# A change to a kernel

A Trainium2 kernel in raw Bass. Each change is traced through the code before it is run; then its result is given, and at the end why.

## The inputs

From the reference program:

~~~python
D_MODEL = 1024
BATCH = 1
SEQ = 256
DEPTH = 2
DEC_BATCH = 8
DEC_SEQ = 4
PAST_LEN = 1024
PAGE_SIZE = 128
N_AB = (DEPTH + 1) // 2
N_C = DEPTH // 2
MLA_HEADS = 8
Q_LORA = 384
KV_LORA = 256
NOPE_DIM = 64
ROPE_DIM = 32
QK_DIM = NOPE_DIM + ROPE_DIM
V_DIM = 64
ROPE_THETA = 10000.0
Q_BLOCK = 128
GLA_HEADS = 4
GLA_DK = 128
GLA_DV = 128
GLA_GATE_RANK = 16
GLA_TAU = 16.0
GLA_CHUNK = 64
S5_GROUP = 16
S5_GROUPS = D_MODEL // S5_GROUP
S5_STATE = 64
DT_MIN = 0.001
DT_MAX = 0.1
D_FF = 4 * D_MODEL
PLE_DIM = 256
EPS = 1e-6
IN_SPLITS = (Q_LORA, KV_LORA, ROPE_DIM, GLA_HEADS * GLA_DK, GLA_HEADS * GLA_DK,
             GLA_HEADS * GLA_DV, GLA_GATE_RANK, GLA_HEADS * GLA_DV)
IN_AB = sum(IN_SPLITS)
MIX_AB = MLA_HEADS * V_DIM + GLA_HEADS * GLA_DV
kernel_name = 'mla_gla_s5_hybrid_step'
~~~

The reference program's inputs, by name, type and shape:

~~~text
x_prompt: float32 [1, 256, 1024]
x_sample: float32 [8, 4, 1024]
cache_ckv: float32 [1, 80, 128, 256]
cache_kpe: float32 [1, 80, 128, 32]
state_gla: float32 [1, 8, 4, 128, 128]
state_s5_re: float32 [1, 8, 64, 64]
state_s5_im: float32 [1, 8, 64, 64]
page_table: int32 [8, 8]
p_prompt: float32 [2, 1, 256, 256]
p_sample: float32 [2, 8, 4, 256]
g_norm_ab: float32 [1, 1024]
w_in_ab: float32 [1, 1024, 2736]
g_qlat: float32 [1, 384]
w_uq: float32 [1, 384, 768]
g_kvlat: float32 [1, 256]
w_ukv: float32 [1, 256, 1024]
g_qh: float32 [1, 96]
g_kh: float32 [1, 96]
w_gla_a2: float32 [1, 16, 512]
b_gla_a: float32 [1, 512]
g_gla_o: float32 [1, 128]
w_out_ab: float32 [1, 1024, 1024]
g_norm_c: float32 [1, 1024]
s5_a_re: float32 [1, 64, 64]
s5_a_im: float32 [1, 64, 64]
s5_log_dt: float32 [1, 64]
s5_b_re: float32 [1, 64, 64, 16]
s5_b_im: float32 [1, 64, 64, 16]
s5_c_re: float32 [1, 64, 16, 64]
s5_c_im: float32 [1, 64, 16, 64]
s5_d: float32 [1, 1024]
w_glu: float32 [1, 1024, 2048]
g_norm_mlp: float32 [2, 1024]
w_up: float32 [2, 1024, 4096]
w_down: float32 [2, 4096, 1024]
g_norm_ple: float32 [2, 1024]
w_ple_gate: float32 [2, 1024, 1024]
w_ple_proj: float32 [2, 256, 1024]
~~~

## The kernel

This version passes the check below. Parts that the changes do not touch are left out, as marked.

~~~python
from contextlib import ExitStack
import numpy as np
import concourse.bass as bass
from concourse import mybir
F32 = mybir.dt.float32
F32R = mybir.dt.float32r
I32 = mybir.dt.int32
ALU = mybir.AluOpType
ACT = mybir.ActivationFunctionType
AX = mybir.AxisListType
P = 128
D, DB = 1024, 8
TP, NS, TS = 256, 8, 4
# ... lines 14 to 17 left out
QB, KB = 3, 2
PAGE, NPG, POOL = 128, 8, 80
NG = NS * NPG // 4
NP = NS * NPG // 2
# ... lines 22 to 27 left out
SB = 32
J = TP // TS + NS
# ... lines 30 to 55 left out
    at, out = 0, {}
# ... lines 57 to 70 left out
S5A, NS5 = lay([("Bre", SB * 128), ("Bim", SB * 128), ("Cre", SB * 5 * 32), ("Cim", SB * 5 * 32), ("room", 512), ("toep", SB * 128),
# ... lines 72 to 93 left out
def plan():
# ... lines 95 to 184 left out
    pairs(30, NP)
# ... lines 186 to 237 left out
def program(nc, ins, outs):
    g = plan()
    ctx = ExitStack()
    with ctx:
        sb = lambda name, n, dt=F32: ctx.enter_context(nc.sbuf_tensor(name, [P, n], dt))
        sem = lambda name: ctx.enter_context(nc.semaphore(name))
# ... lines 244 to 283 left out
        nT, pT, hT, sq, arena = (whole[n] for n in ("nT", "pT", "hT", "sq", "arena"))
# ... lines 285 to 326 left out
        S = ab("S", k=NPG, b=NS, c=32)
# ... lines 328 to 336 left out
        def value_page(n):
            if n < EARLY:
                return early_slots[n // 7][:, n % 7]
            if n < EARLY + SLOTS:
                return cpages[:, n - EARLY]
            return late_slots[:, n - EARLY - SLOTS] if n < NS * NPG - 1 else last_slot
# ... lines 343 to 366 left out
        at = kto
# ... lines 368 to 401 left out
        Bre, Bim = s5("Bre", s=SB, i=4, c=32), s5("Bim", s=SB, i=4, c=32)
        Cre, Cim = s5("Cre", s=SB, i=5, c=32), s5("Cim", s=SB, i=5, c=32)
        toep = s5("toep", s=SB, i=4, c=32)
        a2 = s5("a2", f=FB, t=T)
        to0, a20, b0 = S5A["toep"][0], S5A["a2"][0], S5A["Bre"][0]
        braw = [view(arena, to0 + 512 * i, 512, s=SB, c=16) for i in range(2)]
        craw = [view(arena, to0 + 1024 + 512 * i, 512, s=SB, c=16) for i in range(2)]
        cur = [view(arena, to0 + 2048 + 512 * i, 512, s=SB, c=16) for i in range(2)]
        t16 = [view(arena, to0 + 3072 + 512 * i, 512, s=SB, c=16) for i in range(2)]
# ... lines 411 to 451 left out
        ustk = view(arena, a20, SB * J, s=SB, j=J)
        to = a20 + SB * J
        rcos, rsin, mag = (view(arena, to + SB * JP * i, SB * JP, s=SB, j=JP) for i in range(3))
        rt = [view(arena, to + SB * JP * 2 + 1024 * i, 1024) for i in range(2)]
        vs0 = to + 3 * SB * JP
        vs = view(arena, vs0, 512, r=2, s=SB, b=NS)
        fin0 = vs0 + 512
        fin = view(arena, fin0, 64, r=2, s=SB)
        X = view(arena, b0, 2 * SB * 128, r=2, s=SB, j=128)
        x0v = view(pT, 0, 512, r=2, s=SB, b=NS)
        z = view(const, P, 512, r=2, s=4, j=JP)
        assert CONST["ident"][0] == 0 and CONST["perm"][0] >= P + 512
        zs = [view(const, CONST["perm"][0] + 512 * i, 512, r=2, s=4, j=JP) for i in range(2)]
        wfin = view(const, CONST["perm"][0] + 1024, 64, r=2, s=SB)
        assert CONST["perm"][0] + 1088 <= CONST["page4"][0]
        zt = view(tmp, 0, 512, r=2, s=4, j=JP)
        pq = [view(sq, 512 * i, 512, r=2, s=4, j=JP) for i in range(2)]
        g_rows = view(arena, a20 + FB * T - 512, 512, s=SB, c=16)
        diag_d = view(arena, a20, 1024, s=SB, c=32)
        rsi = rs[:, 0:J]
        xt = view(sq, 0, 1024, o=2, r=2, s=SB, b=NS)
        coef = s5("coef")
        cf = lambda i: coef[:, 32 * i:32 * (i + 1)]
        def sems(names):
            return [sem(n) for n in names.split()]
        (const_in, params_in, w_in, lin_in, p_in0, p_in1, kpe_in, kpe_more_in, table_in, wukT_in, s5raw_in, x0_in, out_done) = sems("const_in params_in w_in lin_in p_in0 p_in1 kpe_in kpe_more_in table_in wukT_in s5raw_in x0_in  out_done")
        main_ready, side_ready, sumsq_step, atto_half = sems("main_ready side_ready sumsq_step atto_half")
        dve_step, act_step = sems("dve_step act_step")
        (ones_set, gr_gate, ga_one, value_ones, qbd_zero, s5_zero, toep_zero, sq_ready, n_ready, cqn_ready, ckvn_ready, kpeg_ready, kpe_squared, kper_ready, qh_ready, kh_ready,
         qbd_ready, qpe_ready, negmax_ready, p_exp, p_ready, softplus_ready, lg_ready, diff_ready, decay_ready, gla_ready,
         vmask_ready, gmix_ready, ckpe_squared, ckpe_scaled, ckpe_ready, m_ready, diag_ready, p_all, states_ready, ksum_ready, ssq_ready, kfactor_ready,
         gate_exp, h_gated, s5_exp, s5_sin, s5_lambda, s5_angle, b_power, c_power, b_copied, c_copied, pow_done, x_start, scan_ready,
         hi_ready, unit_split, n_hi, n_split, a_hi, a_split, p_hi, p_split, gate_ready, pool_step, rotation_ready, turned_back, d_ready, x_ready, samples_in, wfin_ready, x_again, glu_first, squares_added, a_squared, first_hi, piece_split, first_in, latent_factor, gate_scaled, q_hi, q_placed, wuk_hi_ready, wuk_split, page_hi, page_split, first_split) = sems(
            "ones_set gr_gate ga_one value_ones qbd_zero s5_zero toep_zero sq_ready n_ready cqn_ready ckvn_ready kpeg_ready kpe_squared kper_ready qh_ready kh_ready "
            "qbd_ready qpe_ready negmax_ready p_exp p_ready softplus_ready lg_ready diff_ready decay_ready gla_ready "
            "vmask_ready gmix_ready ckpe_squared ckpe_scaled ckpe_ready m_ready diag_ready p_all states_ready ksum_ready ssq_ready kfactor_ready "
            "gate_exp h_gated s5_exp s5_sin s5_lambda s5_angle b_power c_power b_copied c_copied pow_done x_start scan_ready "
            "hi_ready unit_split n_hi n_split a_hi a_split p_hi p_split gate_ready pool_step rotation_ready turned_back d_ready x_ready samples_in wfin_ready x_again glu_first squares_added a_squared first_hi piece_split first_in latent_factor gate_scaled q_hi q_placed wuk_hi_ready wuk_split page_hi page_split first_split")
        unit_in = [sem(f"unit_in{i}") for i in range(RING)]
        s0_in = [sem(f"s0_in{i}") for i in range(GH)]
        s0_out = [sem(f"s0_out{i}") for i in range(GH)]
        crossed_ready = sem("crossed_ready")
        page_in = [sem(f"page_in{i}") for i in range(4)]
        x_in = [sem(f"x_in{i}") for i in range(2)]
        table2_in = sem("table2_in")
        y_out = sem("y_out")
        values_early = sem("values_early")
        values_first = [sem(f"values_first{i}") for i in range(2)]
        values_second = [sem(f"values_second{i}") for i in range(2)]
        half_pages = NS * NPG // 2
        first_pages = range(EARLY, half_pages)
        second_pages = range(half_pages, NS * NPG)
        first_dealt = first_pages[:8], first_pages[8:]
        second_dealt = second_pages[:18], second_pages[18:]
        evacuated = [sem(f"evacuated{i}") for i in range(8)]
        block = ctx.enter_context(nc.Block())
        def result(eng, name):
            kind, bank, n = g.of[name][:3]
            eng.wait_ge(main_ready if kind == "main" else side_ready, n)
            return PS[bank]
        def bank_of(name):
            return evacuated[g.of[name][1]]
        def copied(eng, name, n=None):
            _, bank, _, before, readers = g.of[name]
            eng.wait_ge(evacuated[bank], before + (readers if n is None else n))
        def unit_done(u):
            n = UNITS[u]
            last = {"cq01": "cq1", "cq2kv0": "ckv0", "kv1x": "kpe"}.get(n)
            if last is None:
                if n[:2] in ("gq", "gk", "gr"):
                    last = (n[:2], 2 * int(n[2]) + 1)
                elif n[:2] == "gv":
                    last = ("gv", int(n[2]), 2)
                elif n[:3] == "out":
                    last = ("out", 2 * int(n[3:]) + 1)
                elif n[:2] == "up":
                    last = ("up", int(n[2]), 2 * int(n[4:]) + 1)
                elif n[:5] == "down0":
                    last = ("down", 0, 2 * (int(n[6:]) % 4) + 1, int(n[6:]) // 4)
                elif n[:4] == "down":
                    last = ("down", int(n[4]), int(n[6:]) // 2)
                elif n[:4] == "proj":
                    last = ("proj", int(n[4]), 7)
                elif n[:4] == "gate":
                    last = ("gate", int(n[4]), 2 * int(n[6:]) + 1)
                else:
                    last = ("glu_g", int(n[3:]))
            return g.of[last][2]
        def kpe_pages(eng, page, i, done):
            for j in range(4):
# ... lines 542 to 548 stand in the diff
        def each_block(i, j=None):
            bl = blocks_of(i, j)
            return range(bl.start, bl.stop, bl.step)
        @block.sync
        def _(sp):
            half = DB * T // 2
            for i in range(2):
                sp.dma_start(hT[:, half * i:half * i + half], ins["x"][:, half * i:half * i + half]).then_inc(x_in[i], 16)
                if i == 0:
                    sp.dma_start(par[:, :], ins["param"]).then_inc(params_in, 16)
                lo = UNIT // 2 * i
                sp.dma_start(ring[0][:, lo:lo + UNIT // 2], ins["stream"][0][:, lo:lo + UNIT // 2]).then_inc(unit_in[0] if i else first_in, 16)
            def weights(lo, hi):
                for u in range(lo, hi):
                    if U["out2"] <= u <= U["up0_0"]:
                        sp.wait_ge(main_ready, g.of["ol0"][2])
                    elif u >= RING:
                        sp.wait_ge(main_ready, unit_done(u - RING))
                    sp.dma_start(ring[u % RING][:, :], ins["stream"][u]).then_inc(unit_in[u % RING], 16)
            def page(n):
                return sp.value_load(table2[0:1, n:n + 1], min_val=0, max_val=POOL - 1)
            def page_pairs(lo, hi):
                for p in range(lo, hi):
                    if p >= 4:
                        sp.wait_ge(side_ready, g.of[("kb", p - 4)][2])
                    for j in range(2):
                        sp.dma_start(pages[:, p % 4, j].rearrange("p k n -> p (k n)"),
                                     ins["ckvT"][bass.ds(page(2 * p + j), 1)].rearrange("o p n -> (o p) n")).then_inc(page_in[p % 4], 16)
            first = U["out2"]
            weights(1, RING)
            sp.dma_start(const[:, :], ins["const"]).then_inc(const_in, 16)
            sp.dma_start(table2[0:1, :], ins["table"]).then_inc(table2_in, 16)
            sp.wait_ge(table2_in, 16)
            for u in range(RING, first):
                weights(u, u + 1)
# ... lines 584 to 597 stand in the diff
            sp.dma_start(hT[:, :], ins["x_by_step"]).then_inc(x_again, 16)
            weights(first + 1, len(UNITS))
            for lo, hi in ((0, 2), (2, 4), (4, 6), (6, 7), (7, 8)):
                sp.wait_ge(h_gated, 16 + hi)
                sp.dma_start(outs["y"][:, lo * T:hi * T], hT[:, lo * T:hi * T]).then_inc(y_out, 16)
            sp.wait_ge(y_out, 16 * 5)
        @block.gpsimd
        def _(pool):
            for i, v in enumerate((1.0 / 1024, 1.0 / 96, 1.0 / 128, 1.0)):
                pool.memset(ones[:, i * P:(i + 1) * P], v).then_inc(ones_set, 1)
            pool.memset(eps[:, :], EPS).then_inc(ones_set, 1)
            pool.memset(ga[0:32, :], 1.0).then_inc(ga_one, 1)
            pool.memset(ctok[:, 256:257], 1.0).then_inc(value_ones, 1)
            pool.memset(ab("qbd"), 0.0).then_inc(qbd_zero, 1)
            pool.memset(ab("qpe"), 0.0).then_inc(qbd_zero, 1)
            pool.dma_start(table[0:1, :], ins["table"]).then_inc(table_in, 16)
            pool.wait_ge(table_in, 16)
            def page(n):
                return pool.value_load(table[0:1, n:n + 1], min_val=0, max_val=POOL - 1)
            for i in range(POOL_GROUPS):
                kpe_pages(pool, page, i, kpe_in)
            pool.dma_start(arena[:, 0:AB["cqn"][0]], ins["wu"]).then_inc(w_in, 16)
            pool.dma_start(arena[:, So + 1024:So + 2048], ins["wukT"]).then_inc(wukT_in, 16)
            pool.dma_start(lin[0:17, :], ins["lin"]).then_inc(lin_in, 16)
            pool.dma_start(pT[:, :], ins["p"][0]).then_inc(p_in0, 16)
            pool.wait_ge(ckvn_ready, 1)
            pool.dma_start(outs["ckv"], ab("ckvn")).then_inc(out_done, 16)
            copied(pool, "kpe")
            pool.dma_start(outs["kpe"], kpen[64:96, :]).then_inc(out_done, 16)
            for p in range(AHEAD):
                pool.wait_ge(page_hi, p + 1)
                pool.tensor_tensor(pages_lo[:, p % 4].rearrange("p j k n -> p (j k n)"), pages[:, p % 4].rearrange("p j k n -> p (j k n)"),
                                   as_whole(pages_hi[:, p % 4].rearrange("p j k n -> p (j k n)")), ALU.subtract).then_inc(first_split, 1)
            pool.wait_ge(main_ready, g.of[("k", H - 1)][2])
            pool.wait_ge(wuk_hi_ready, 2)
            for cols in (slice(32, 288), slice(320, WUK)):
                pool.tensor_tensor(wuk_lo[:, :, cols], wuk[:, :, cols], as_whole(wuk_hi[:, :, cols]), ALU.subtract).then_inc(wuk_split, 1)
# ... lines 635 to 640 stand in the diff
                    pool.wait_ge(gla_ready, 2)
                pool.dma_start(s0[h].rearrange("p b v -> p (b v)"), ins["s0"][h]).then_inc(s0_in[h], 16)
            for h in range(GH):
                copied(pool, ("gs", h, 1))
            for h in range(GH):
                pool.dma_start(outs["gla_p"][h], st[:, h, 3]).then_inc(out_done, 16)
            for h in (1, 3):
                for i, c in su_turns(h):
                    copied(pool, ("su", i, c))
                for i in (h - 1, h):
                    pool.dma_start(outs["gla_s"][i], s0[i].rearrange("p b v -> p (b v)")).then_inc(s0_out[i], 16)
# ... lines 652 to 661 stand in the diff
                pool.wait_ge(s0_out[i], 16)
            for i, n in enumerate(("b_re", "b_im")):
                pool.dma_start(arena[:, to0 + 512 * i:to0 + 512 * i + 512], ins[n]).then_inc(s5raw_in, 16)
            for i, n in enumerate(("c_re", "c_im")):
                pool.dma_start(arena[:, to0 + 1024 + 512 * i:to0 + 1536 + 512 * i], ins[n]).then_inc(s5raw_in, 16)
            pool.dma_start(arena[:, a20 + FB * T - 512:a20 + FB * T], ins["g_rows"]).then_inc(s5raw_in, 16)
            c0 = S5A["Cre"][0]
            pool.memset(arena[:, b0:c0], 0.0).then_inc(s5_zero, 1)
            pool.wait_ge(main_ready, g.of[("down", 0, 7, 2)][2])
            rows = view(arena, c0, 2 * SB * 5 * 32, n=2 * SB * 5, c=32)
# ... lines 672 to 679 stand in the diff
            def link(ins):
                step[0] += 1
                ins.then_inc(pool_step, 1)
                pool.wait_ge(pool_step, step[0])
            tt = lambda o, x, y, op: link(pool.tensor_tensor(o, x, y, op))
            small = [rt[i][:, 0:32] for i in range(2)]
            def squared(out, x):
                tt(small[0], x[0], x[0], ALU.mult)
                tt(small[1], x[1], x[1], ALU.mult)
                tt(out[0], small[0], small[1], ALU.subtract)
                tt(small[0], x[0], x[1], ALU.mult)
                tt(out[1], small[0], small[0], ALU.add)
            power = [(cf(0), cf(1)), (cf(2), cf(3))]
            squared(power[0], (cf(6), cf(5)))
            squared(power[1], power[0])
            for _ in range(2):
                tt(cf(4), cf(4), cf(4), ALU.mult)
            link(pool.memset(rcos[:, :, 0:1], 1.0))
# ... lines 698 to 703 stand in the diff
                    tt(a, rcos[:, :, 0:n], cr, ALU.mult)
                    tt(b, rsin[:, :, 0:n], ci, ALU.mult)
                    tt(out[:, :, n:2 * n], a, b, op)
                n *= 2
                if n < JP:
                    squared(power[1 - at], power[at])
                at = 1 - at
            for half in range(2):
                sixteen = slice(16 * half, 16 * half + 16)
                link(pool.tensor_copy(mag[:, sixteen].rearrange("p (q b) j -> p b q j", q=4),
                                      bc(cf(4)[:, sixteen].rearrange("p (b q) -> p b q", q=4).unsqueeze(3), [P, 4, 4, JP])))
            pool.memset(mag[:, :, 0:1], 0.0).then_inc(rotation_ready, 1)
            pool.wait_ge(main_ready, g.of[("proj", 0, 7)][2])
            pool.dma_start(pT[:, 0:512], ins["x0"]).then_inc(x0_in, 16)
            pool.wait_ge(states_ready, 1)
            pool.dma_start(outs["s5_p"], arena[:, fin0:fin0 + 64]).then_inc(out_done, 16)
            pool.dma_start(outs["s5_s"], arena[:, vs0:vs0 + 512]).then_inc(out_done, 16)
            pool.dma_start(pT[:, :], ins["p"][1]).then_inc(p_in1, 16)
            pool.wait_ge(out_done, 16 * (2 + GH + 2))
        @block.tensor
        def _(pe):
            def bank(name):
                _, b, _, before, _ = g.of[name]
                if before:
                    pe.wait_ge(evacuated[b], before)
                return PS[b]
            def ready(ins, name):
                ins.then_inc(main_ready if g.of[name][0] == "main" else side_ready, 1)
            def unit(name):
                u = U[name]
                pe.wait_ge(unit_in[u % RING], 16 * (u // RING + 1))
                return ring[u % RING]
            def sumsq_part(k, b):
                ps = bank(("ss", k)) if b == 0 else PS[g.of[("ss", k)][1]]
                pe.wait_ge(sq_ready, 8 * k + b + 1)
                if k == 3:
                    for t in range(TS):
                        mm = pe.matmul(ps[32 * t:32 * t + 32, 0:J], o1024[:, 0:32], sq3[:, b % 4, J * t:J * t + J], start=b == 0, stop=b == DB - 1,
                                       skip_group_check=True)
                else:
                    mm = pe.matmul(ps[:, 0:T], o1024, sq3[:, b % 4], start=b == 0, stop=b == DB - 1)
                if b == DB - 1:
                    ready(mm, ("ss", k))
                else:
                    mm.then_inc(sumsq_step, 1)
            def sumsq_of_two(k):
                ps = bank(("ss", k))
                pe.wait_ge(squares_added, 3 * LATE.index(k) + 3)
                pe.matmul(ps[:, 0:T], o1024, sq3[:, 0], start=True, stop=False)
                ready(pe.matmul(ps[:, 0:T], o1024, sq3[:, 1], start=False, stop=True), ("ss", k))
            def split_unit(name):
                u = U[name]
                v = SPLITS.index(u)
                pe.wait_ge(unit_split, v + 1)
                return hi_part(v), lo_parts[u % RING]
            def project_split(name, w, col, width, rhs, wait=None, blocks=DB, last=True, first=True):
                ps = bank(name) if first else PS[g.of[name][1]]
                which = range(blocks) if isinstance(blocks, int) else blocks
                wh, wl = (x[:, 0:which.stop * width].rearrange("p (k n) -> p k n", n=width) for x in w)
                for k in which:
                    if wait:
                        wait(k)
                    xh, xl = rhs(k)
                    pe.matmul(ps[:, 0:T], wh[:, k, col:col + P], xh, start=first and k == which[0], stop=False)
                    pe.matmul(ps[:, 0:T], wh[:, k, col:col + P], xl, start=False, stop=False)
                    mm = pe.matmul(ps[:, 0:T], wl[:, k, col:col + P], xh, start=False, stop=last and k == which[-1])
                if last:
                    ready(mm, name)
            nsplit = lambda k: (nhi[:, k], nlo[:, k])
            up1_split = lambda k: (nhi[:, k], up1_lo[:, k])
            up_split = lambda k: (up_nhi[:, k], up_lo[:, k])
            in_split = lambda k: (in_nhi[:, k], nlo[:, k])
            def split_wait(k):
                return lambda b: pe.wait_ge(n_split, 8 * k + b + 1)
            def up_first_units(L, rhs, use):
                for last in range(2):
                    for u in range(2):
                        w = split_unit(f"up{L}_{u}")
                        for c in range(2):
                            project_split(("up", L, 2 * u + c), w, P * c, 256, rhs, split_wait(use) if u == c == 0 else None,
# ... lines 784 to 786 left out
            def project(name, w, col, m, width, rhs, wait=None, base=0, off=0, blocks=DB, last=True, first=True):
                ps = bank(name) if first else PS[g.of[name][1]]
                which = range(blocks) if isinstance(blocks, int) else blocks
# ... lines 790 to 821 left out
            for name, first, n in (("cqss", 0, QB), ("ckvss", QB, KB)):
                ps = bank(name)
                for i in range(n):
                    copied(pe, f"cq{i}" if first == 0 else f"ckv{i}")
# ... lines 826 to 1085 left out
            def weighted_values(c):
# ... lines 1087 to 1091 left out
                for i in range(2):
                    if c == 0:
                        pe.wait_ge(values_first[i], 16 * len(first_dealt[i]))
                    else:
                        pe.wait_ge(values_second[i], 16 * len(second_dealt[i]))
                ps = bank(f"ol{c}")
                pe.matmul(ps[:, 0:257], snf[0:TN, P * c:P * c + P], ctok[0:TN, :], start=True, stop=False, skip_group_check=True)
                for kk in range(NPG):
                    for b in range(4 * c, 4 * c + 4):
                        at, n = 32 * (b - 4 * c), NPG * b + kk
                        mm = pe.matmul(ps[at:at + 32, 0:257], S[:, kk, b], value_page(n), start=False, stop=kk == NPG - 1 and b == 4 * c + 3,
# ... lines 1103 to 1114 left out
            pairs(30, NP)
# ... lines 1116 to 1155 left out
                            w = split_unit(f"down{L}_{2 * i + half}")
                            project_split(("down", L, i), w, 0, P, lambda k: (a2hi[:, 16 * half + k], a2lo[:, 16 * half + k]),
                                          (lambda k: pe.wait_ge(a_split, FB + 16 * half + k + 1)) if i == 0 else None,
                                          blocks=16, first=half == 0, last=half == 1)
                    return
                up_first_units(0, up_split, 1)
                for kind, c, i in BLOCKS0[4:]:
                    if i % 2 == 0:
                        w = split_unit(f"{kind}0_{4 * c + i // 2}")
                    if kind == "up":
                        project_split(name0(kind, c, i), w, P * (i % 2), 256, up_split)
                    else:
                        project_split(name0(kind, c, i), w, P * (i % 2), 256, lambda k: (half_hi[c % 2][:, k], half_lo[c % 2][:, k]),
                                      (lambda k: pe.wait_ge(a_split, 8 * c + k + 1)) if i == 0 else None)
            def lag_products(first):
                pe.wait_ge(b_copied, 16)
                pe.wait_ge(c_copied, 20)
                pe.wait_ge(s5_zero, 3)
                banks = [bank(("G", first + k)) for k in range(4)]
                for s in range(4):
                    for bm, cm in ((Bre, Cre), (Bim, Cim)):
                        for k in range(4):
                            blk = 4 * (first + k) + s
                            pe.matmul(banks[k][32 * k:32 * k + 32, P * s:P * s + P], bm[:, blk, 3], cm[:, blk, 0:4].rearrange("p i c -> p (i c)"),
                                      start=s == 0 and bm is Bre, stop=False, skip_group_check=True)
                if first == 0:
                    pe.wait_ge(d_ready, 2)
                for s in range(4):
                    for k in range(4):
                        mm = pe.matmul(banks[k][32 * k:32 * k + 32, P * s:P * s + 32], ident[0:32, 0:32], diag_d[0:32, 4 * (first + k) + s],
                                       start=False, stop=s == 3, skip_group_check=True)
                        if s == 3:
                            ready(mm, ("G", first + k))
            def b_turned(i):
                ps = bank(("BT", i))
                bm = (Bre, Bim)[i % 2]
                for s in range(4):
                    mm = pe.transpose(ps[:, P * s:P * s + P], bm[:, 4 * (i // 2) + s].rearrange("p i c -> p (i c)"), ident)
                ready(mm, ("BT", i))
            def shifted(i):
                ps = bank(("u", i))
                b = 4 * (i // 4)
                pe.wait_ge(h_gated, b + 4)
                for t in range(TS):
                    mm = pe.matmul(ps[32 * t:32 * t + 32, 0:4 * J], ident[:, 32 * (i % 4):32 * (i % 4) + 32],
                                   h3[:, b:b + 4, J * t:J * t + J], start=True, stop=True, skip_group_check=True)
                ready(mm, ("u", i))
            def ple(L):
                if L == 1:
                    wp = split_unit(f"proj{L}")
                    pe.wait_ge(p_split, 1)
                    w = split_unit(f"gate{L}_0")
                    project_split(("proj", L, 0), wp, 0, D, lambda k: (phi[:, k], plo[:, k]), blocks=2)
                    project_split(("gate", L, 0), w, 0, 256, nsplit, split_wait(4), blocks=range(7), last=False)
                    sumsq_of_two(5)
                    project_split(("gate", L, 0), w, 0, 256, nsplit, split_wait(4), blocks=range(7, 8), first=False)
                    for i in range(1, 8):
                        project_split(("proj", L, i), wp, P * i, D, lambda k: (phi[:, k], plo[:, k]), blocks=2)
                        if i and i % 2 == 0:
                            w = split_unit(f"gate{L}_{i // 2}")
                        project_split(("gate", L, i), w, P * (i % 2), 256, nsplit)
                    return
                pe.wait_ge(p_in0, 16)
                wp = unit(f"proj{L}")
                for i in range(8):
                    project(("proj", L, i), wp, P * i, P, D, lambda k: p3[:, k], blocks=2)
                    if i % 2 == 0:
                        w = unit(f"gate{L}_{i // 2}")
                    project(("gate", L, i), w, P * (i % 2), P, 256, nk, norm_wait(0) if i == 0 else None)
                    if i == 0:
                        sumsq_of_two(2)
                    if 2 <= i <= 3:
                        lag_products(4 * i - 8)
                    for n in turns(i):
                        b_turned(n)
                    if i >= 2:
                        sumsq_part(3, i - 2)
            mlp(0)
            ple(0)
            sumsq_part(3, 6)
# ... lines 1236 to 1246 stand in the diff
            for i in range(9, 12):
                copied(pe, ("BT", i))
            for i in range(8):
                copied(pe, ("G", i))
            keep_busy(bank(("v5", 0))[:, 0:T], 1)
            def inputs(i, j):
                copied(pe, ("u", i))
                ps = bank(("v5", 2 * i + j))
                for n, blk in enumerate(each_block(i, j)):
                    for r, bm in enumerate((Bre, Bim)):
                        mm = pe.matmul(ps[:, (2 * n + r) * J:(2 * n + r) * J + J], bm[:, blk].rearrange("p i c -> p (i c)"), ustk[:, blk],
                                       start=n == 0 and r == 0, stop=n == 1 and r == 1, skip_group_check=True)
                ready(mm, ("v5", 2 * i + j))
            def outputs(i):
                ps = bank(("y5", i))
                for n, blk in enumerate(each_block(i)):
                    pe.matmul(ps[:, J * n:J * n + J], toep[:, blk].rearrange("p i c -> p (i c)"), ustk[:, blk],
                              start=n == 0, stop=False, skip_group_check=True)
                if i >= 5:
                    keep_busy(bank(("y5", i + 1) if i < 7 else ("glu_a", 0))[:, 0:T], 3)
                pe.wait_ge(samples_in, i + 1)
                pe.wait_ge(turned_back, i + 1)
                for n, blk in enumerate(each_block(i)):
                    o = ps[:, J * n + 1:J * n + J]
                    pe.matmul(o, Cre[:, blk, 1:5].rearrange("p i c -> p (i c)"), X[:, 0, blk, 1:J], start=False, stop=False, skip_group_check=True)
                    mm = pe.matmul(o, Cim[:, blk, 1:5].rearrange("p i c -> p (i c)"), X[:, 1, blk, 1:J], start=False, stop=n == 3, skip_group_check=True)
                ready(mm, ("y5", i))
            for i in range(-3, 8):
                if i + 3 == 4:
                    for n in range(12, 16):
                        copied(pe, ("BT", n))
                if i + 3 < 8:
                    inputs(i + 3, 0)
                    inputs(i + 3, 1)
                if i + 6 < 8:
                    shifted(i + 6)
                if i >= 0:
                    outputs(i)
            glu_split = lambda k: (glu_nhi[:, k], nlo[:, k])
            def glu_pieces(i, lo, hi, wait=None):
                w = hi_part(SPLITS.index(U[f"glu{i}"])), lo_parts[U[f"glu{i}"] % RING]
                for name, col in (("glu_a", 0), ("glu_g", P)):
                    project_split((name, i), w, col, 256, glu_split, wait, blocks=range(lo, hi), last=hi == DB, first=lo == 0)
            pe.wait_ge(glu_first, 1)
            glu_pieces(0, 0, 4, split_wait(2))
            split_unit("glu0")
            glu_pieces(0, 4, 8, split_wait(2))
            for i in range(1, 8):
                split_unit(f"glu{i}")
                glu_pieces(i, 0, 8)
            mlp(1)
            ple(1)
        @block.scalar
        def _(act):
            step = [0]
            def link(ins):
                step[0] += 1
                ins.then_inc(act_step, 1)
                act.wait_ge(act_step, step[0])
            def squares(k):
                for b in range(DB):
                    square(k, b)
            def h_final(k, b):
                if k == 0:
                    act.wait_ge(x_in[b // 4], 16)
                elif k in (1, 2, 5):
                    copied(act, ("out", b) if k == 1 else down_done(k // 3, b))
                else:
                    act.wait_ge(h_gated, 8 * (k - 3) + b + 1)
            def square(k, b):
                h_final(k, b)
                slot = b % 4
                if k in LATE and b >= 4:
                    act.wait_ge(squares_added, 3 * LATE.index(k) + b // 2 - 1)
                    slot = 2 + b % 2
                elif b >= 4:
                    act.wait_ge(sumsq_step, b - 3)
                act.activation(sq3[:, slot], h3[:, b], ACT.Square).then_inc(sq_ready, 1)
            def gained_hi(k, b, gain, to=nhi):
                h_final(k, b)
# ... lines 1327 to 1422 left out
            def squared_keys(lo, hi):
                for p in range(lo, hi):
# ... lines 1425 to 1433 left out
                    if p + AHEAD < NP:
# ... lines 1435 to 1511 left out
            squared_keys(30, NP)
# ... lines 1513 to 1574 left out
            act.wait_ge(s5_zero, 1)
# ... lines 1576 to 1586 left out
            def c_copies(e):
                act.wait_ge(c_power, e + 1)
                src = craw if e == 0 else (cur, braw)[e % 2]
                for r, dst in enumerate((Cre, Cim)):
                    for half in range(2):
                        lo = 64 * half
                        act.activation(dst[lo:lo + 64, :, e, 16 * half:16 * half + 16], src[r][lo:lo + 64], ACT.Copy,
                                       scale=1.0 if r == 0 else -1.0).then_inc(c_copied, 1)
# ... lines 1595 to 1608 left out
            def turned_b_and_square(i):
# ... lines 1610 to 1616 left out
                if i == 3:
                    act.wait_ge(toep_zero, 1)
# ... lines 1619 to 1697 left out
        def _(dve):
            step = [0]
            V = nc.vector
            def link(ins):
                step[0] += 1
                ins.then_inc(dve_step, 1)
# ... lines 1704 to 1748 left out
            for i in range(2):
                in_ahead(("cq2kv0", "kv1x")[i])
                ps = result(dve, f"ckv{i}")
                copied(dve, f"ckv{i}", 1)
                V.tensor_scalar(ckvn[:, i], ps[:, 0:T], prm("g_kvlat")[:, i:i + 1], None, ALU.mult).then_inc(bank_of(f"ckv{i}"), 1)
# ... lines 1754 to 1766 left out
            for name, n, x, done in (("cqss", QB, cqn, cqn_ready), ("ckvss", KB, ckvn, ckvn_ready)):
                dve.wait_ge(latent_factor, 1 if n == QB else 2)
                V.tensor_tensor(x, x, bc((tA if n == QB else tB).unsqueeze(1), [P, n, T]), ALU.mult).then_inc(done, 1)
# ... lines 1770 to 1872 left out
            def key_sums(lo, hi):
                ss = ssq.rearrange("p (k b) h -> p k b h", b=NS)
                for p in range(lo, hi):
# ... lines 1876 to 1888 left out
                    if p + AHEAD < NP:
# ... lines 1890 to 2042 left out
            key_sums(30, NP)
# ... lines 2044 to 2120 left out
            def s5_prepare():
# ... lines 2122 to 2165 left out
                def cmul(out, x, cr, ci, done, between=(0, 0)):
                    cr, ci = (bc(c.unsqueeze(2), [P, SB, 16]) for c in (cr, ci))
# ... lines 2168 to 2173 left out
                    V.tensor_tensor(out[1], t16[0], t16[1], ALU.add).then_inc(done, 1)
# ... lines 2175 to 2188 left out
                for e in range(1, 4):
# ... lines 2190 to 2192 left out
                    if e == 3:
                        dve.wait_ge(c_copied, 8)
# ... lines 2195 to 2199 left out
                def last_power():
                    dve.wait_ge(c_power, 4)
                    dve.wait_ge(c_copied, 12)
# ... lines 2203 to 2205 left out
                    V.tensor_tensor(diag_d[0:32], bc(cst("ident")[0:32, 0:32].unsqueeze(1), [32, SB, 32]), bc(cf(13)[0:32].unsqueeze(2), [32, SB, 32]),
# ... lines 2207 to 2217 left out
            def turned_b(i):
                if i == 2:
                    dve.wait_ge(toep_zero, 1)
# ... lines 2221 to 2294 left out
            def final_states():
# ... lines 2296 to 2299 left out
                V.tensor_tensor(p1, wfin, bc(rcos[:, :, JP - 1].unsqueeze(1), [P, 2, SB]), ALU.mult)
                link(V.tensor_tensor(p2, wfin, bc(rsin[:, :, JP - 1].unsqueeze(1), [P, 2, SB]), ALU.mult))
# ... lines 2302 to 2308 left out
            for o in range(2):
                link(V.tensor_tensor(xt[:, o], x0v, bc(M[:, o].unsqueeze(3), [P, 2, SB, NS]), ALU.mult))
# ... lines 2311 to 2342 left out
        at, n = CONST[name]
# ... lines 2344 to 2348 left out
    same = (q[:, None] // TS == q[None, :] // TS) & (q[:, None] <= q[None, :])
# ... lines 2350 to 2374 left out
def arrays(a):
# ... lines 2376 to 2385 left out
    at = np.cumsum([0, 384, 256, 32, 512, 512, 512, 16, 512])
    cq, ckv, kpe, gq, gk, gv, ga, gr = (win[:, at[i]:at[i + 1]] for i in range(8))
    third = blocks(np.concatenate([ckv[:, P:], kpe, ga, np.zeros((D, 2 * P - P - 48), f)], 1))
    stream = [blocks(cq[:, 0:256]), blocks(np.concatenate([cq[:, 256:], ckv[:, :P]], 1)),
# ... lines 2390 to 2424 left out
    put("s5_d", np.tile(a["s5_d"][0].reshape(SB, 32).T, (4, 1)))
    put("g_s5", np.tile(a["g_norm_c"][0].reshape(SB, 32).T, (4, 1)))
# ... lines 2427 to 2436 left out
    states = lambda w: w.reshape(SB, P, 16).transpose(1, 0, 2).reshape(P, -1)
    r = {
# ... lines 2439 to 2444 left out
        "ckv": a["cache_ckv"][0],
# ... lines 2446 to 2450 left out
        "g_rows": np.repeat(a["g_norm_c"][0].reshape(SB, 2, 16).transpose(1, 0, 2).reshape(2, -1), 64, axis=0),
        "x0": np.concatenate([a[n][0].reshape(NS, SB, P).transpose(2, 1, 0).reshape(P, -1) for n in ("state_s5_re", "state_s5_im")], 1),
    }
    return {k: np.ascontiguousarray(v) for k, v in r.items()}
OUTS = {"y": (P, DB * T), "ckv": (P, KB * T), "kpe": (32, T), "gla_p": (GH, P, GD), "gla_s": (GH, P, NS * GD),
        "s5_p": (P, 64), "s5_s": (P, 512)}
def kernel(**inputs):
# ... lines 2458 to 2460 left out
    data = arrays(inputs)
    ins = {k: nc.dram_tensor(f"in_{k}", v.shape, mybir.dt.from_np(v.dtype), kind="ExternalInput").ap() for k, v in data.items()}
    outs = {k: nc.dram_tensor(f"out_{k}", s, F32, kind="ExternalOutput").ap() for k, s in OUTS.items()}
    program(nc, ins, outs)
# ... lines 2465 to 2468 left out
    y, ckv, kpe = tokens(got["y"], DB).reshape(TS, J, D).transpose(1, 0, 2).reshape(T, D), tokens(got["ckv"], KB), got["kpe"].T
    c = np.ascontiguousarray
    s5p = got["s5_p"].reshape(P, 2, SB).transpose(1, 2, 0).reshape(2, 1, 1, 64, 64)
    s5s = got["s5_s"].reshape(P, 2, SB, NS).transpose(1, 3, 2, 0).reshape(2, 1, NS, 64, 64)
    return (c(y[:TP])[None], c(y[TP:]).reshape(NS, TS, D), c(ckv[:TP])[None, None], c(kpe[:TP])[None, None],
            c(got["gla_p"])[None, None], c(s5p[0]), c(s5p[1]),
            c(ckv[TP:]).reshape(1, NS, TS, 256), c(kpe[TP:]).reshape(1, NS, TS, 32),
            c(got["gla_s"].reshape(GH, P, NS, GD).transpose(2, 0, 1, 3))[None], c(s5s[0]), c(s5s[1]))
~~~

## The check

Each version is built for the chip and then run in the instruction-level simulator with its race detector on. The run must end, and the outputs must be finite and agree with the reference within bounds. A version can fail by a data race, a semaphore race, a deadlock, NaN or inf, wrong values, a read of memory that it has not written, or a refusal by the build. The simulator fills memory that was never written with NaN and refuses most reads of bytes that still belong to an earlier tile.

## Change 1, to the kernel above

~~~diff
--- before.py
+++ after.py
@@ -542,7 +542,7 @@
                 eng.dma_start(kpe[32 * j:32 * j + 32, i, :], ins["kpeT"][bass.ds(page(4 * i + j), 1)].rearrange("o p k -> (o p) k")).then_inc(done, 16)
         def value_pages(eng, page, which, done):
             for n in which:
-                eng.dma_start(value_page(n)[:, 0:256], ins["ckv"][bass.ds(page(n), 1)].rearrange("o p n -> (o p) n")).then_inc(done, 16)
+                eng.dma_start(value_page(n)[:, 0:256], ins["ckv"][bass.ds(page[n] if isinstance(page, dict) else page(n), 1)].rearrange("o p n -> (o p) n")).then_inc(done, 16)
         def blocks_of(i, j=None):
             at = 16 * (i // 4) + i % 4
             return slice(at, at + 13, 4) if j is None else slice(at + 8 * j, at + 8 * j + 5, 4)
@@ -584,14 +584,16 @@
                 if POOL_GROUPS <= u + POOL_GROUPS - RING < NG:
                     kpe_pages(sp, page, u + POOL_GROUPS - RING, kpe_more_in)
             sp.wait_ge(main_ready, g.of[("gr", GH - 1)][2])
-            page_pairs(0, NP)
+            page_pairs(0, 4)
+            numbers = {n: page(n) for n in (*first_dealt[1], *second_dealt[1])}
+            page_pairs(4, NP)
             sp.wait_ge(gmix_ready, GH)
             for i, c in su_turns(GH - 1):
                 copied(sp, ("su", i, c))
-            value_pages(sp, page, first_dealt[1], values_first[1])
-            value_pages(sp, page, second_dealt[1][:-1], values_second[1])
+            value_pages(sp, numbers, first_dealt[1], values_first[1])
+            value_pages(sp, numbers, second_dealt[1][:-1], values_second[1])
             sp.wait_ge(s0_out[3], 16)
-            value_pages(sp, page, second_dealt[1][-1:], values_second[1])
+            value_pages(sp, numbers, second_dealt[1][-1:], values_second[1])
             sp.wait_ge(side_ready, g.of[("kb", NP - 1)][2])
             weights(first, first + 1)
             sp.wait_ge(values_second[0], 16 * len(second_dealt[0]))
@@ -635,6 +637,7 @@
             for v in early_slots:
                 pool.memset(v[:, :, 256:257], 1.0).then_inc(value_ones, 1)
             value_pages(pool, page, range(EARLY), values_early)
+            numbers = {n: page(n) for n in (*first_dealt[0], *second_dealt[0])}
             pool.wait_ge(main_ready, g.of[("att", H - 1)][2])
             for h in range(GH):
                 if h == 3:
@@ -652,10 +655,10 @@
             pool.wait_ge(gmix_ready, GH)
             for v in (cpages, late_slots):
                 pool.memset(v[:, :, 256:257], 1.0).then_inc(value_ones, 1)
-            value_pages(pool, page, first_dealt[0], values_first[0])
+            value_pages(pool, numbers, first_dealt[0], values_first[0])
             pool.wait_ge(s0_out[3], 16)
             pool.memset(last_slot[:, 256:257], 1.0).then_inc(value_ones, 1)
-            value_pages(pool, page, second_dealt[0], values_second[0])
+            value_pages(pool, numbers, second_dealt[0], values_second[0])
             copied(pool, "oa")
             pool.wait_ge(out_done, 16 * (2 + GH))
             for i in range(GH):
@@ -672,8 +675,6 @@
             for half in range(2):
                 pool.memset(rows[64 * half:64 * half + 64, :, 16 - 16 * half:32 - 16 * half], 0.0).then_inc(s5_zero, 1)
             pool.wait_ge(s5_zero, 3)
-            pool.wait_ge(c_copied, 20)
-            pool.memset(arena[:, to0:to0 + SB * 128], 0.0).then_inc(toep_zero, 1)
             for i in range(8):
                 pool.wait_ge(main_ready, g.of[("down", 0, i, 3)][2])
             step = [0]
@@ -698,6 +699,10 @@
             link(pool.memset(rsin[:, :, 0:1], 0.0))
             n, at = 1, 1
             while n < JP:
+                if n == 8:
+                    pool.wait_ge(c_copied, 20)
+                    pool.memset(arena[:, to0:to0 + SB * 128], 0.0).then_inc(toep_zero, 1)
+                    pool.wait_ge(toep_zero, 1)
                 pr, pi = (bc(x.unsqueeze(2), [P, SB, n]) for x in power[at])
                 a, b = (rt[i][:, 0:SB * n].rearrange("p (s n) -> p s n", n=n) for i in range(2))
                 for out, cr, ci, op in ((rcos, pr, pi, ALU.subtract), (rsin, pi, pr, ALU.add)):
@@ -1236,11 +1241,11 @@
             def keep_busy(ps, times):
                 for _ in range(times):
                     pe.matmul(ps, ident, h3[:, 0], start=True, stop=True, skip_group_check=True)
-            for i in range(3):
-                shifted(i)
             b_turned(12)
             keep_busy(bank(("BT", 13))[:, 0:T], 3)
             b_turned(13)
+            for i in range(3):
+                shifted(i)
             sumsq_part(3, 7)
             b_turned(14)
             b_turned(15)
~~~

### Trace

1. The hunks in order.
 - (a) `value_pages`: the page number comes from `page[n]` when a dict is passed. It touches the `ckv` DMA source index only.
 - (b) sync: `page_pairs(0, NP)` becomes (0, 4), a dict of loads from `table2`, then (4, NP). Three `value_pages` calls use the dict.
 - (c) gpsimd: a dict of loads from `table` after the early pages.
 - (d) gpsimd: two `value_pages` calls use that dict.
 - (e) gpsimd: `wait_ge(c_copied, 20)` and the memset of `toep` leave the place before the `down` waits.
 - (f) gpsimd: the same pair enters the rotation loop at `n == 8`, with a wait on `toep_zero`.
 - (g) tensor: `shifted(0..2)` moves behind `b_turned(12)`, the `keep_busy` on BT 13's bank, and `b_turned(13)`.

2. Dict keys. NS*NPG = 64 and `half_pages` = 32. `second_dealt[0]` is pages 32..49 and `second_dealt[1]` is 50..63. `first_dealt[0]` is eight pages from EARLY, and `first_dealt[1]` is the rest up to 31. The sync dict holds `first_dealt[1]` and `second_dealt[1]`, and its calls ask for `first_dealt[1]`, `[:-1]` (50..62) and `[-1:]` (63). The gpsimd dict holds `first_dealt[0]` and `second_dealt[0]`, and its calls ask for exactly those. No key is missing. `value_pages(pool, page, range(EARLY), ...)` passes a function, so the isinstance test picks the call.

3. Do the early loads read tables that have landed? On sync, `sp.wait_ge(table2_in, 16)` stands before every load. On gpsimd, `pool.wait_ge(table_in, 16)` does. The Trainium skill's page on DMA says that the full 16 means all data landed. The loads only move earlier, away from any later overwrite. Closed.

4. Do the held values fit and stay valid? Sync holds 14 values plus `first_dealt[1]`; gpsimd holds 18 + 8 = 26. If EARLY is 14, sync holds 24; EARLY's line is left out. The held values stay live across `page_pairs(4, NP)`, which makes 56 more loads on sync. The passing code already makes 64 loads in the page pairs, so temporary values are reused in some way. No printed line gives the register limit, and the Trainium skill does not say. `value_load` returns a value rather than a bare register that the kernel rewrites, so staleness is not indicated. A build refusal remains a small open risk.

5. The sync split. `page_pairs(0, 4)` takes p = 0..3, where `if p >= 4` is false. `page_pairs(4, NP)` starts at p = 4 with a wait on kb 0, and ends at p = 31 with a wait on kb 27. `page_in[p % 4]` gets the same increments in the same order. Nothing in the inserted loads waits on another engine.

6. The value destinations. Sync still waits `gmix_ready` and the `su` copies before `first_dealt[1]`, and `s0_out[3]` before page 63. Gpsimd still waits `s0_out[3]` and sets `last_slot` before its second batch. The DMA counts stay equal to `16 * len(...)`, which is what `weighted_values` waits for. Closed.

7. Hunk (f): is n == 8 reached exactly once? `z` is 512 = 2*4*JP, so JP = 64. The values of n are 1, 2, 4, 8, 16, 32, and then 64 stops the loop. At 8 the memset runs once and `toep_zero` becomes 1. The wait on 1 is met by that single increment. The memset does not use `link`, so `pool_step` and `step[0]` stay aligned.

8. What does the memset overwrite? `braw`, `craw`, `cur` and `t16` fill to0 to to0 + 4096, which is SB*128. The memset is still behind `c_copied` 20. `c_copies` gives 4 increments for each e in 0..4, so 20 means that the last C copy is done, and that copy depends on the last power. The rotation buffers start at a20 + 32*72 = a20 + 2304. `rcos`, `rsin` and `rt`/`mag` end at a20 + 8448, within `a2` and apart from `toep`. The first three doublings do not touch `toep`.

9. Can the later `toep_zero` make a cycle? DVE waits for it in `turned_b(2)` and ACT at i = 3. The pool engine now first waits for `("down", 0, 7, 3)`. PE produces that in `mlp(0)`, before `ple(0)`, and the BT transposes come in `ple(0)` or after. A consumer of the groups of `ple(0)` therefore already stands behind that matmul in PE order. The skill's TensorE page says that MATMULs start and complete in program order. `c_copied` 20 comes from `last_power` and `c_copies(4)`, which print waits only on `c_power` and `c_copied`. `rotation_ready` is later than `toep_zero`, as before. No cycle shows.

10. The removed wait had a second effect. It stood before `squared(power[0], (cf(6), cf(5)))`, the writes of cf(0)..cf(3), and the squarings of cf(4). Are DVE's writes of `coef` still ordered before these? The remaining guard is `main_ready` for `("down", 0, 0..7, 3)`. If DVE finishes the coefficients before it serves the last up/down blocks of layer 0, the chain DVE to PE to pool orders them. The DVE lines of `s5_prepare` and its place among the evacuations are left out.

11. What is visible about that place? The first power products need the factors. `last_power` is a separate function, called apart from the first four powers, and `diag_d` in it reads `cf(13)`, outside the cf(0)..cf(4) that pool writes. `diag_d` lies at a20, in `a2`, which suggests that only this last part waits for late down products. The basic factors and B then come earlier. If the last power reads cf(5) and cf(6), pool only reads those too. The suspicion is not confirmed by any printed line; a data race stays possible.

12. Hunk (g), signal counts. `ready` increments `main_ready` or `side_ready` in PE order, while `result` waits for the number that `plan()` fixed. `plan()` is not altered. If `u` and `BT` were of one kind, u 0's count would be met by BT 12 and its reader would run before `shifted(0)`. If they are of different kinds, each kind's order is unchanged: u 0, 1, 2, and BT 12, 13. The kinds stand in lines left out. Two sequences exist so that groups can interleave freely, but which names belong to each is not shown.

13. Hunk (g), banks. `bank(("BT", 12))` waits for evacuations planned before it. If these included u 0's, PE would wait for ever, as u 0 now follows. The plan is left out here too. `keep_busy` writes BT 13's bank only after `bank(...)` has waited, and `b_turned(13)` overwrites it on the same engine. Its operand `h3[:, 0]` is read as before; it formerly stood behind `shifted(0)`'s wait `h_gated >= 4`.

14. That last point needs a check: does `keep_busy` now read `h3[:, 0]` while `h_gated` writes block 0? Before the change, `pe.wait_ge(h_gated, 4)` in `shifted(0)` preceded it. Now `sumsq_part(3, 6)` precedes it, with `sq_ready >= 8*3 + 6 + 1` = 31. ACT's `square(3, b)` calls `h_final(3, b)`, which waits `h_gated >= 8*0 + b + 1`. For b = 6 that is `h_gated >= 7`. So PE is already behind seven gated blocks, block 0 included. Closed. It also means that `shifted(0..2)` never stalls there on `h_gated`.

15. Weighing. Page numbers, counts, the memset position and the `keep_busy` read all close. Three points rest on unseen lines: the plan's kinds and banks for u and BT, the ordering of `coef` without the earlier `c_copied` wait, and the number of live registers. No printed line establishes a fault. The riskiest new access with a visible answer is the `keep_busy` read of `h3[:, 0]`, closed by `act.wait_ge(h_gated, 8 * (k - 3) + b + 1)` through `sq_ready`. The forecast is a pass. A data race, from `coef` or a mismatched count, is the likeliest alternative.

Verdict before the run: it passes the check (chance of passing: 66 in 100).

### Result

The version passed the check. It also gave the right result on a Trainium2 chip.

## Why change 1 passed

A near version failed with a data race:

~~~text
RaceCondition: Serialization hazard (Pool instruction with Q7 core 0 writing SBUF partitions 64-79 then Pool instruction with Q7 core 4 writing SBUF partitions 64-79): the earlier instruction is Pool instruction #138 and engine Pool is only synchronized with Pool instructions through #136 when the current instruction issues; two Q7 cores both reading, or both writing, the same 16 SBUF partitions at the same time can corrupt data and hang the Pool engine (seen on trn2 hardware). Make the Pool engine wait for the earlier instruction's completion before it issues the current one.
Earlier instruction:
[cut]
~~~

From that version to this one:

~~~diff
--- before.py
+++ after.py
@@ -675,4 +675,5 @@
             for half in range(2):
                 pool.memset(rows[64 * half:64 * half + 64, :, 16 - 16 * half:32 - 16 * half], 0.0).then_inc(s5_zero, 1)
+            pool.wait_ge(s5_zero, 3)
             for i in range(8):
                 pool.wait_ge(main_ready, g.of[("down", 0, i, 3)][2])
@@ -700,7 +701,7 @@
             while n < JP:
                 if n == 8:
-                    pool.wait_ge(s5_zero, 3)
                     pool.wait_ge(c_copied, 20)
                     pool.memset(arena[:, to0:to0 + SB * 128], 0.0).then_inc(toep_zero, 1)
+                    pool.wait_ge(toep_zero, 1)
                 pr, pi = (bc(x.unsqueeze(2), [P, SB, n]) for x in power[at])
                 a, b = (rt[i][:, 0:SB * n].rearrange("p (s n) -> p s n", n=n) for i in range(2))
~~~

The weak place is the start-partition change on the Pool queue. The loop over `rows[64 * half:64 * half + 64, ...]` ends with a memset that starts at partition 64, so core 0 writes partitions 64-79. The next Pool compute instruction is now the first `tt` of `squared(power[0], (cf(6), cf(5)))`. It starts at partition 0 over 128 partitions, so core 4 writes 64-79. `link` waits only after issuing its own instruction. What keeps the two apart is `pool.wait_ge(s5_zero, 3)`, which stays directly after the `rows` loop.

The near version had moved that wait to `n == 8`, behind many `tt` calls. Its message fits: core 0, then core 4, both writing 64-79, with Pool synchronized only through #136 when #138 was the earlier instruction. The message does not name the code lines. The `half = 1` memset is the only Pool compute instruction in the printed code that starts at partition 64, so it is #138, and the next Pool compute instruction is the first `tt`.

The rule comes from the message: Pool must wait for the earlier instruction's completion. The skill's GPSIMD page agrees that consecutive Pool instructions are no barrier between cores. The `toep` memset at `n == 8` and its neighbours all start at partition 0, so this core mismatch does not arise there. A version that lacks only `pool.wait_ge(toep_zero, 1)` was not run.

The trace in hindsight. The forecast was right. The deciding place was not tested: steps 7 and 8 count `n` and the `toep` bytes but never compare the start partitions of the `rows` memset and the first `tt`, nor name `pool.wait_ge(s5_zero, 3)`. Step 14 does close the `keep_busy` read, through `sq_ready` 31 and `h_gated` 7. Steps 10 and 11 rested on left-out DVE lines and partly a guess, steps 12 and 13 on the left-out plan, and step 4 on an unstated register limit. The result settles that the build holds the values, and shows no reported race on `coef` and no count or bank fault from moving `shifted`. The passing version has none of these as a reported fault.

To carry over. When a wait or instruction moves on the Pool queue, compare the start partitions of the compute instructions that become neighbours.
